# Output-column split of the expert combine, the last expert's tail and the final layer norm

A Trainium2 kernel in Tile, reviewed for correctness before it was run.

## The reference

~~~python
import jax, jax.numpy as jnp
from jax import lax
import numpy as np
D_MODEL = 1024
BATCH = 1
SEQ = 256
DEPTH = 1
HEAD_DIM = 64
SWA_Q_HEADS = 8
SWA_KV_HEADS = 2
SWA_GROUP = SWA_Q_HEADS // SWA_KV_HEADS
WINDOW = 128
FOX_HEADS = 8
Q_BLOCK = 128
N_EXPERTS = 32
TOP_K = 4
D_FF = D_MODEL
SWIGLU_LIMIT = 7.0
SWIGLU_ALPHA = 1.702
EXPERT_BLOCK = 256
LN_EPS = 1e-5
DEEPNORM_ALPHA = (2.0 * DEPTH) ** 0.25
DEEPNORM_BETA = (8.0 * DEPTH) ** -0.25
SWA_Q_W = SWA_Q_HEADS * HEAD_DIM
SWA_KV_W = SWA_KV_HEADS * HEAD_DIM
FOX_W = FOX_HEADS * HEAD_DIM
IN_SPLITS = (SWA_Q_W, SWA_KV_W, SWA_KV_W, FOX_W, FOX_W, FOX_W, FOX_HEADS, D_MODEL, D_MODEL)
IN_WIDTH = sum(IN_SPLITS)
kernel_name = 'hybrid_swa_sink_fox_moe_deepnorm'
def _alibi_slopes(n):
    return jnp.asarray(2.0 ** (-8.0 * np.arange(1, n + 1) / n), dtype=jnp.float32)
def _layer_norm(x, g, b):
    xf = x.astype(jnp.float32)
    mu = jnp.mean(xf, axis=-1, keepdims=True)
    var = jnp.mean(jnp.square(xf - mu), axis=-1, keepdims=True)
    y = (xf - mu) * lax.rsqrt(var + LN_EPS) * g.astype(jnp.float32) + b.astype(jnp.float32)
    return y.astype(x.dtype)
def _sliding_window_sink_attention(q, k, v, sink):
    B, S = q.shape[0], q.shape[1]
    nb = S // WINDOW
    qb = q.reshape(B, nb, WINDOW, SWA_KV_HEADS, SWA_GROUP, HEAD_DIM)
    def with_prev(t):
        tb = t.reshape(B, nb, WINDOW, SWA_KV_HEADS, HEAD_DIM)
        prev = jnp.pad(tb[:, :-1], ((0, 0), (1, 0), (0, 0), (0, 0), (0, 0)))
        return jnp.concatenate([prev, tb], axis=2)
    kx, vx = with_prev(k), with_prev(v)
    scores = jnp.einsum('bnqkgd,bnskd->bnkgqs', qb, kx).astype(jnp.float32) * (HEAD_DIM ** -0.5)
    qi = jnp.arange(WINDOW)[:, None]
    sj = jnp.arange(2 * WINDOW)[None, :]
    dist = qi + WINDOW - sj
    key_pos = jnp.arange(nb)[:, None, None] * WINDOW - WINDOW + sj[None]
    valid = (dist >= 0) & (dist < WINDOW) & (key_pos >= 0)
    slopes = _alibi_slopes(SWA_Q_HEADS).reshape(SWA_KV_HEADS, SWA_GROUP)
    scores = scores - slopes[:, :, None, None] * dist.astype(jnp.float32)
    scores = jnp.where(valid[None, :, None, None], scores, -jnp.inf)
    sink_col = jnp.broadcast_to(sink.astype(jnp.float32)[None, None, :, :, None, None], scores.shape[:-1] + (1,))
    probs = jax.nn.softmax(jnp.concatenate([scores, sink_col], axis=-1), axis=-1)[..., :-1]
    out = jnp.einsum('bnkgqs,bnskd->bnqkgd', probs.astype(v.dtype), vx)
    return out.reshape(B, S, SWA_Q_W)
def _forgetting_attention(q, k, v, log_f):
    B, S = q.shape[0], q.shape[1]
    nb = S // Q_BLOCK
    c = jnp.cumsum(log_f, axis=1)
    c_keys = jnp.transpose(c, (0, 2, 1))
    key_pos = jnp.arange(S)
    qs = jnp.swapaxes(q.reshape(B, nb, Q_BLOCK, FOX_HEADS, HEAD_DIM), 0, 1)
    cs = jnp.swapaxes(c.reshape(B, nb, Q_BLOCK, FOX_HEADS), 0, 1)
    def block(args):
        qb, cb, i = args
        s = jnp.einsum('bqhd,bshd->bhqs', qb, k).astype(jnp.float32) * (HEAD_DIM ** -0.5)
        s = s + jnp.transpose(cb, (0, 2, 1))[..., None] - c_keys[:, :, None, :]
        q_pos = i * Q_BLOCK + jnp.arange(Q_BLOCK)
        s = jnp.where(key_pos[None, :] <= q_pos[:, None], s, -jnp.inf)
        p = jax.nn.softmax(s, axis=-1)
        return jnp.einsum('bhqs,bshd->bqhd', p.astype(v.dtype), v)
    out = lax.map(block, (qs, cs, jnp.arange(nb, dtype=jnp.int32)))
    return jnp.swapaxes(out, 0, 1).reshape(B, S, FOX_W)
def _moe(x, w_router, b_router, w_gate_up, b_gate_up, w_down, b_down):
    B, S, D = x.shape
    N = B * S
    NK = N * TOP_K
    xt = x.reshape(N, D)
    logits = (xt @ w_router + b_router).astype(jnp.float32)
    top_val, top_idx = lax.top_k(logits, TOP_K)
    gates = jax.nn.softmax(top_val, axis=-1)
    flat_e = top_idx.reshape(-1)
    flat_tok = jnp.arange(NK, dtype=jnp.int32) // TOP_K
    flat_w = gates.reshape(-1)
    order = jnp.argsort(flat_e)
    sorted_e = flat_e[order]
    counts = jnp.bincount(flat_e, length=N_EXPERTS)
    padded = ((counts + EXPERT_BLOCK - 1) // EXPERT_BLOCK) * EXPERT_BLOCK
    ends = jnp.cumsum(padded)
    starts = ends - padded
    count_starts = jnp.cumsum(counts) - counts
    rank = jnp.arange(NK, dtype=jnp.int32) - count_starts[sorted_e]
    slot = starts[sorted_e] + rank
    R = ((NK + EXPERT_BLOCK - 1) // EXPERT_BLOCK) * EXPERT_BLOCK + N_EXPERTS * EXPERT_BLOCK
    n_blocks = R // EXPERT_BLOCK
    slot_tok = jnp.zeros((R,), jnp.int32).at[slot].set(flat_tok[order])
    slot_w = jnp.zeros((R,), jnp.float32).at[slot].set(flat_w[order])
    block_e = jnp.minimum(jnp.searchsorted(ends, jnp.arange(n_blocks) * EXPERT_BLOCK, side='right'), N_EXPERTS - 1)
    xs = xt[slot_tok].reshape(n_blocks, EXPERT_BLOCK, D)
    def expert_block(args):
        xb, e = args
        h = xb @ w_gate_up[e] + b_gate_up[e]
        gate, up = h[:, :D_FF], h[:, D_FF:]
        gate = jnp.minimum(gate, SWIGLU_LIMIT)
        up = jnp.clip(up, -SWIGLU_LIMIT, SWIGLU_LIMIT)
        act = gate * jax.nn.sigmoid(gate * SWIGLU_ALPHA) * (up + 1.0)
        return act @ w_down[e] + b_down[e]
    ys = lax.map(expert_block, (xs, block_e)).reshape(R, D)
    out = jnp.zeros((N, D), ys.dtype).at[slot_tok].add(ys * slot_w[:, None].astype(ys.dtype))
    return out.reshape(B, S, D)
def setup_inputs(seed: int = 0) -> dict:
    key = jax.random.key(seed)
    ks = jax.random.split(key, 20)
    beta = DEEPNORM_BETA
    def dense(k, shape, fan_in, scale=1.0):
        return jax.random.normal(k, shape, jnp.float32) * (scale * fan_in ** -0.5)
    kin = jax.random.split(ks[0], len(IN_SPLITS))
    in_scales = (1.0, 1.0, beta, 1.0, 1.0, beta, 1.0, 1.0, 1.0)
    w_in = jnp.concatenate([dense(kin[i], (DEPTH, D_MODEL, w), D_MODEL, in_scales[i]) for i, w in enumerate(IN_SPLITS)], axis=-1)
    return {
        'x': jax.random.normal(ks[1], (BATCH, SEQ, D_MODEL), jnp.float32),
        'w_in': w_in,
        'b_forget': 2.0 + 4.0 * jax.random.uniform(ks[2], (DEPTH, FOX_HEADS), jnp.float32),
        'sink': 0.5 * jax.random.normal(ks[3], (DEPTH, SWA_KV_HEADS, SWA_GROUP), jnp.float32),
        'w_proj_swa': dense(ks[4], (DEPTH, SWA_Q_W, D_MODEL), SWA_Q_W, beta),
        'w_proj_fox': dense(ks[5], (DEPTH, FOX_W, D_MODEL), FOX_W, beta),
        'w_out': dense(ks[6], (DEPTH, D_MODEL, D_MODEL), D_MODEL, beta),
        'ln1_g': 1.0 + 0.02 * jax.random.normal(ks[7], (DEPTH, D_MODEL), jnp.float32),
        'ln1_b': 0.02 * jax.random.normal(ks[8], (DEPTH, D_MODEL), jnp.float32),
        'w_router': dense(ks[9], (DEPTH, D_MODEL, N_EXPERTS), D_MODEL),
        'b_router': 0.01 * jax.random.normal(ks[10], (DEPTH, N_EXPERTS), jnp.float32),
        'w_gate_up': dense(ks[11], (DEPTH, N_EXPERTS, D_MODEL, 2 * D_FF), D_MODEL, beta),
        'b_gate_up': 0.01 * jax.random.normal(ks[12], (DEPTH, N_EXPERTS, 2 * D_FF), jnp.float32),
        'w_down': dense(ks[13], (DEPTH, N_EXPERTS, D_FF, D_MODEL), D_FF, beta),
        'b_down': 0.01 * jax.random.normal(ks[14], (DEPTH, N_EXPERTS, D_MODEL), jnp.float32),
        'ln2_g': 1.0 + 0.02 * jax.random.normal(ks[15], (DEPTH, D_MODEL), jnp.float32),
        'ln2_b': 0.02 * jax.random.normal(ks[16], (DEPTH, D_MODEL), jnp.float32),
    }
def reference(x, w_in, b_forget, sink, w_proj_swa, w_proj_fox, w_out, ln1_g, ln1_b, w_router, b_router, w_gate_up, b_gate_up, w_down, b_down, ln2_g, ln2_b):
    B, S, _ = x.shape
    split_points = [int(p) for p in np.cumsum(IN_SPLITS)[:-1]]
    h = x
    for layer in range(DEPTH):
        proj = h @ w_in[layer]
        qa, ka, va, qf, kf, vf, fl, ga, gf = jnp.split(proj, split_points, axis=-1)
        ya = _sliding_window_sink_attention(
            qa.reshape(B, S, SWA_KV_HEADS, SWA_GROUP, HEAD_DIM),
            ka.reshape(B, S, SWA_KV_HEADS, HEAD_DIM),
            va.reshape(B, S, SWA_KV_HEADS, HEAD_DIM),
            sink[layer]) @ w_proj_swa[layer]
        log_f = jax.nn.log_sigmoid(fl.astype(jnp.float32) + b_forget[layer].astype(jnp.float32))
        yf = _forgetting_attention(
            qf.reshape(B, S, FOX_HEADS, HEAD_DIM),
            kf.reshape(B, S, FOX_HEADS, HEAD_DIM),
            vf.reshape(B, S, FOX_HEADS, HEAD_DIM),
            log_f) @ w_proj_fox[layer]
        mix = jax.nn.sigmoid(ga) * ya + jax.nn.sigmoid(gf) * yf
        h = _layer_norm(DEEPNORM_ALPHA * h + mix @ w_out[layer], ln1_g[layer], ln1_b[layer])
        m = _moe(h, w_router[layer], b_router[layer], w_gate_up[layer], b_gate_up[layer], w_down[layer], b_down[layer])
        h = _layer_norm(DEEPNORM_ALPHA * h + m, ln2_g[layer], ln2_b[layer])
    return h
_drawn_inputs = setup_inputs
def setup_inputs(seed=0):
    import zlib
    import numpy as np
    out = dict(_drawn_inputs(seed))
    spreads = {}
    factors = {'b_forget': 41.224,
     'sink': 24.195,
     'b_router': 6.54,
     'b_gate_up': 26.253,
     'b_down': 8.0,
     'ln2_g': 8.11,
     'ln2_b': 8.14}
    for name, (base, spread) in spreads.items():
        noise = np.random.default_rng([zlib.crc32(name.encode()), seed]).standard_normal(out[name].shape)
        drawn = base * np.exp(spread * noise) if base else spread * noise
        out[name] = __import__('jax').numpy.asarray(drawn.astype(out[name].dtype))
    for name, factor in factors.items():
        out[name] = (out[name] * factor).astype(out[name].dtype)
    return out
~~~

## The kernel before

This version failed with a data race:

~~~text
PsumBankConflict: PSUM bank conflict (core 0): PE WRITE(acc01_2200) and the earlier PE WRITE(acc01_2200) both use PSUM bank 5, partitions 0-31, and nothing orders them: the earlier instruction is PE instruction #1486 and engine PE is only synchronized with PE instructions through #1452. PSUM collision: two Tensor Engine matmuls from different row tiles (stationary operands at SBUF partitions 64 and 0, tiling mode 64x128) write the same PSUM bank quadrant (partitions 0-127 and 0-127) without ordering. The PE array runs different row tiles of one tiling mode concurrently; on trn2 this is NRT error 1004 (PSUM_COLLISION) at 4 or more fp32 columns per matmul and silently wrong sums at 1-2 columns. Order the two with a semaphore wait, or put them on different banks. (neuron-cc's scheduler fences such pairs, in a pass concourse does not run; Tile serializes the accesses to each PSUM bank.)
Prior Instruction I-2510 :  PE Matmult wait:S[DVE_49]>=324 out=[dt.float32@acc01_2200_set+256:[[512, 128], [1, 256]]] in=[dt.float32@D_sb_2464_set+33024:[[512, 64], [1, 256]], dt.float32@GT_2291_set+16384:[[256, 64], [1, 128]]] start_tensor_calc=True stop_tensor_calc=False tile_size=(64, 128) tile_position=(64, 0) 
Current Instruction I-2511 :  PE Matmult out=[dt.float32@acc01_2200_set:[[512, 128], [1, 256]]] in=[dt.float32@D_sb_2464_set+256:[[512, 64], [1, 256]], dt.float32@GT_2291_set:[[256, 64], [1, 128]]] start_tensor_calc=False stop_tensor_calc=False tile_size=(64, 128) tile_position=(0, 0) 
~~~

Parts that the change does not touch are left out, as marked.

~~~python
import math
from contextlib import ExitStack
import numpy as np
import concourse.bass as bass
import concourse.tile as tile
from concourse import mybir
from concourse.bass import ds
F32 = mybir.dt.float32
F32R = mybir.dt.float32r
I32 = mybir.dt.int32
AF = mybir.ActivationFunctionType
OP = mybir.AluOpType
AX = mybir.AxisListType
ET = mybir.EngineType
PSUM = bass.MemoryType.PSUM
P = 128
D = 1024
T = 256
NE = 32
CAP = 64
NEXTRA = T // CAP - 1
NSLOT = 16
OVER = 12
REST = 10
SMALL = 20
EPS = 1e-5
ALPHA = 2.0 ** 0.25
BIG = 1.0e30
QA, KA, VA, QF, KF, VF, FL, GA, GF, WIN = 0, 512, 640, 768, 1280, 1792, 2304, 2312, 3336, 4360
def layer(tc, x, w_in, b_forget, sink, w_proj_swa, w_proj_fox, w_out, ln1_g, ln1_b, w_router, b_router,
# ... lines 31 to 33 left out
    w_gate_up, w_down = w_gate_up[0], w_down[0]
    pe, act, dve, pool, sp = nc.tensor, nc.scalar, nc.vector, nc.gpsimd, nc.sync
    def row_bcast(ap, n):
        return bass.AP(tensor=ap.tensor, offset=ap.offset, ap=[[0, P], [1, n]])
    with ExitStack() as ctx:
        per = ctx.enter_context(tc.tile_pool(name="per", bufs=1))
        slot_of = [4, 5, 1, 0, 7, 8, 2, 3, 9, 6]
        small = ExitStack()
        slots = {i: small.enter_context(tc.tile_pool(name=f"slot{i}", bufs=1, side="right")) for i in reversed(slot_of)}
        ctx.enter_context(tc.manual_schedule())
        def slot_tile(i, dt=F32):
            return slots[i].tile([P, 4096], dt, name="w", tag="w")
        h_perm = per.tile([P, 2, 8, P], F32, name="h_perm")
        ident = per.tile([P, P], F32, name="ident")
        bT = per.tile([P, 8, 2, NE], F32, name="bT")
        iota_s = per.tile([P, CAP], F32, name="iota_s")
        posm = per.tile([P, 2, NE], F32, name="posm")
        gate = per.tile([P, 2, NE], F32, name="gate")
        novf = per.tile([1, 1], I32, name="novf")
        oexp = per.tile([1, NSLOT], I32, name="oexp")
        ooff = per.tile([P, NSLOT], F32, name="ooff")
        cnt = per.tile([P, NE], F32, name="cnt")
        ones = per.tile([P, P], F32, name="ones")
        eps = per.tile([P, 1], F32, name="eps")
        gcol = per.tile([P, 2, 8], F32, name="gcol")
        warm = per.tile([P, 1], F32, name="warm")
        tri = per.tile([P, P], F32, name="tri")
        alpha_i = per.tile([P, P], F32, name="alpha_i")
        gb = per.tile([P, 2, D], F32, name="gb")
        top = per.tile([P, 2, 8], F32, name="top")
        mask = per.tile([P, 2, NE], F32, name="mask")
        sel = per.tile([P, 2, 4, NE], F32, name="sel")
        def carve(tl, state, shape):
# ... lines 67 to 71 left out
            if len(shape) > 1:
                v = v.rearrange("p (" + " ".join(names) + ") -> p " + " ".join(names),
                                **{k: s for k, s in zip(names, shape)})
            return v
        flip = [0]
        def evac(dst, src, scale=None):
            flip[0] ^= 1
            if flip[0]:
                act.activation(dst, src, AF.Copy, scale=1.0 if scale is None else scale)
            elif scale is None:
                dve.tensor_copy(dst, src)
            else:
                dve.tensor_scalar(dst, src, scale, None, op0=OP.mult)
        def table(func):
            act.activation(warm, eps, func)
        def split(hi, lo, src):
            act.activation(hi, src, AF.Copy)
            dve.tensor_tensor(lo, src, hi.bitcast(F32), op=OP.subtract)
        items = [("G", 0, q) for q in range(4)]
        for e in range(1, NE - 1):
            items += [("G", e, q) for q in range(4)] + [("D", e - 1, q) for q in range(2)]
        items += [("D", NE - 2, q) for q in range(2)] + [(k, NE - 1, q) for k, n in (("G", 4), ("D", 2)) for q in range(n)]
        where, nxt, big = {}, [0], []
        def fetch(kind, e, q, r, n=1):
            src, m = (w_gate_up, 2) if kind == "G" else (w_down, 4)
            src = src[e].rearrange("a (p c) n -> p (a c) n", c=8)[:, m * q:m * q + m * n, :]
            sp.dma_start(r.rearrange("p (c n) -> p c n", c=m * n), src)
        def fetch_last(r):
            src, dst = w_down[NE - 1].rearrange("(p c) n -> p c n", c=8), r.rearrange("p (c n) -> p c n", c=8)
            for c0 in (0, 2, 4):
                sp.dma_start(dst[:, c0:c0 + 2], src[:, c0:c0 + 2])
            src, dst = [a.rearrange("p c (k h n) -> p c k h n", k=2, h=2) for a in (src, dst)]
            for h, c0, c1 in ((0, 6, 8), (1, 6, 7), (1, 7, 8)):
                for c in range(c0, c1):
                    sp.dma_start(dst[:, c, :, h], src[:, c, :, h])
        def big_tile():
            return big[nxt[0] // 2 % 5].tile([P, 2 * 4096], F32, name="ww", tag="ww")
        def load_next(n=1):
            while n > 0 and nxt[0] < len(items):
                i = nxt[0]
                kind, e, q = items[i]
                if i < SMALL:
                    where[kind, e, q] = slot_tile(slot_of[i % 10])
                    fetch(kind, slice(e, e + 1), q, where[kind, e, q])
                    m = 1
                else:
                    if not big:
                        small.close()
                        for u in reversed(range(5)):
                            big.append(ctx.enter_context(tc.tile_pool(name=f"two{u}", bufs=1, side="right")))
                        big.reverse()
                    r = big_tile()
                    where[kind, e] = r
                    for a in range(2):
                        where[kind, e, q + a] = r[:, 4096 * a:4096 * a + 4096]
                    if i + 2 < len(items):
                        fetch(kind, slice(e, e + 1), q, r, 2)
                    else:
                        fetch_last(r)
# ... lines 131 to 148 left out
        with tc.tile_pool(name="hd", bufs=1) as hd:
            x_sb = hd.tile([P, 2, D], F32, name="x_sb")
            for t in range(2):
                sp.dma_start(x_sb[:, t], x[t * P:(t + 1) * P])
            wr = hd.tile([P, 8, NE], F32, name="wr")
            brt = hd.tile([P, NE], F32, name="brt")
            lnr = hd.tile([16, P], F32, name="lnr")
            SUBS = [[(KA, 128)], [(VA, 128), (FL, 8)], [(QA, 128), (QA + 256, 128)], [(QA + 128, 128), (QA + 384, 128)]]
            SUBS += [[(n0, 256)] for b in (QF, KF, VF, GA, GA + 512, GF, GF + 512) for n0 in (b, b + 256)]
            waits = [raw[:, 0:2048], raw[:, 2048:4096], s8[:, 2048:4096]]
            raws = {}
            def load_in(i):
# ... lines 161 to 163 left out
                o = 0
                for n0, m in SUBS[i]:
                    dst = r[:, 8 * o:8 * (o + m)].rearrange("p (c n) -> p c n", n=m)
                    sp.dma_start(dst, w_in_v[:, :, n0:n0 + m])
                    raws[i].append(dst)
                    o += m
            p2_ctx = ExitStack()
            with ExitStack() as at_ctx:
                at_pool = ExitStack()
                at = at_pool.enter_context(tc.tile_pool(name="at", bufs=1))
                pjp = at_ctx.enter_context(tc.tile_pool(name="pj", bufs=2, space=PSUM))
                scp = at_ctx.enter_context(tc.tile_pool(name="sc", bufs=3, space=PSUM))
                tpp = at_ctx.enter_context(tc.tile_pool(name="tp", bufs=3, space=PSUM))
                for i in range(3):
                    load_in(i)
                jp = kf[:, 0, :P].bitcast(I32)
                pool.iota(jp, pattern=[[1, P]], base=0, channel_multiplier=-1)
                dve.tensor_scalar(ident, jp, 0.0, None, op0=OP.is_equal)
                dve.tensor_scalar(alpha_i, ident, ALPHA, None, op0=OP.mult)
                pool.iota(iota_s, pattern=[[1, CAP]], base=1, channel_multiplier=0,
                          allow_small_or_imprecise_dtypes=True)
                dve.memset(eps, EPS)
                pool.memset(ones, 1.0)
                bfb = at.tile([P, 8], F32, name="bfb")
                sp.dma_start(bfb, row_bcast(b_forget, 8))
                snk = at.tile([P, 8], F32, name="snk")
                sp.dma_start(snk, row_bcast(sink, 8))
                dve.tensor_scalar(tri, jp, 0.0, None, op0=OP.is_ge)
                neg1 = at.tile([P, P], F32R, name="neg1")
                act.activation(neg1, ones, AF.Copy, scale=-1.0)
                odd = at.tile([P, 2], F32, name="odd")
                bgu = s8[:2 * NE, 0:1024]
                for k in range(2):
                    sp.dma_start(bgu[NE * k:NE * k + NE], b_gate_up[0][:, 1024 * k:1024 * k + 1024])
                v = at.tile([P, 2, 640], F32, name="v")
                cau = at.tile([P, 2, P], F32, name="cau")
                swa = at.tile([P, 3, P], F32, name="swa")
                dve.tensor_scalar(cau[:, 1], jp, 0.0, -BIG, op0=OP.is_gt, op1=OP.mult)
                dve.tensor_scalar(swa[:, 1], jp, 0.0, BIG, op0=OP.is_le, op1=OP.mult)
                tmp = cau[:, 0]
                dve.tensor_scalar(tmp, jp, -1.0, None, op0=OP.mult)
                for b in (0, 2):
                    dve.tensor_sub(swa[:, b], tmp, cau[:, 1])
                dve.scalar_tensor_tensor(swa[:, 1], tmp, float(P), swa[:, 1], op0=OP.add, op1=OP.add)
                dve.memset(cau[:, 0], 0.0)
                dve.tensor_reduce(odd[:, 0:1], ident[:, 1::2], axis=AX.X, op=OP.add)
                dve.tensor_reduce(odd[:, 1:2], ident[:, 0::2], axis=AX.X, op=OP.add)
                LF = at.tile([P, 2, 2, P], F32, name="S", bufs=2)
                pool.memset(LF, 0.0)
                x_v = x_sb.rearrange("p t (i c) -> p t c i", c=8)
                def turn_x(t, c0):
                    pt = (tpp if t else pjp).tile([P, 4, P], F32, name="tp" if t else "pj")
# ... lines 216 to 240 left out
                def projT(i, dst, scale=None):
                    hi, lo = hls[i]
                    n = hi.shape[2] // P
                    pt = pjp.tile([P, 2, T], F32, name="pj")
# ... lines 245 to 251 left out
                def projN(i, dst):
                    hi, lo = hls[i]
                    n = hi.shape[2]
                    pt = pjp.tile([P, 2, 256], F32, name="pj")
# ... lines 256 to 263 left out
                fl = at.tile([P, 2, 8], F32, name="fl")
# ... lines 265 to 275 left out
                lf = at.tile([P, 2, 8], F32, name="lf")
                z, az, e1, u1, ln_u, d1, m1 = [at.tile([P, 2, 8], F32, name=f"lf{i}") for i in range(7)]
# ... lines 278 to 293 left out
                cum = at.tile([P, 2, 384], F32R, name="cum")
                cq = at.tile([P, 2, 8], F32, name="cq")
                def cums():
                    pt = tpp.tile([P, 2, T], F32, name="tp")
# ... lines 298 to 301 left out
                    hi = at.tile([P, 2, T], F32R, name="S", bufs=2)
                    act.activation(hi, pt, AF.Copy)
                    even = hi.bitcast(F32)
                    lo = at.tile([P, 2, T], F32, name="PT")
# ... lines 306 to 310 left out
                    pq = tpp.tile([P, 2, 8], F32, name="tp")
# ... lines 312 to 319 left out
                nsnk = at.tile([P, 8], F32, name="nsnk")
                dve.tensor_scalar(nsnk, snk, -1.0, None, op0=OP.mult)
                st, PTs = {}, {}
                PTb.append(at.tile([P, 2, 384], F32, name="PT"))
                def scores(i):
# ... lines 325 to 327 left out
                    sc = [scp.tile([P, 384], F32, name="sc") for _ in range(2)]
# ... lines 329 to 338 left out
                    S = at.tile([P, 2, 384], F32, name="S", bufs=2)
                    mx = at.tile([P, 2, 2], F32, name="mx", bufs=2)
                    sm = at.tile([P, 2, 2], F32, name="sm", bufs=2)
# ... lines 342 to 361 left out
                    if not fox:
                        es = at.tile([P, 2, 2], F32, name="es", bufs=2)
# ... lines 364 to 372 left out
                def transposes(i):
                    S, PT = st[i], PTb[i % 2]
                    for s in range(2):
                        pt = tpp.tile([P, 384], F32, name="tp")
# ... lines 377 to 380 left out
                def pv(i):
                    fox, j = divmod(i, 4)
                    PT = PTs[i]
                    yt = tpp.tile([P, T], F32, name="tp")
# ... lines 385 to 391 left out
                def split_u(u):
# ... lines 393 to 402 left out
                    else:
                        w_r = p2.tile([P, 2, 512], F32R, name="w_r", bufs=5)
# ... lines 405 to 408 left out
                for i in range(10):
# ... lines 410 to 421 left out
                    if i == 0:
                        pt = tpp.tile([P, 8, 2 * NE], F32, name="tp")
# ... lines 424 to 446 left out
                    if i == 8:
                        at_pool.close()
                        p2 = p2_ctx.enter_context(tc.tile_pool(name="p2", bufs=1))
# ... lines 450 to 457 left out
            xp = ctx.enter_context(tc.tile_pool(name="xp", bufs=2, space=PSUM))
            gp = ctx.enter_context(tc.tile_pool(name="gp", bufs=2, space=PSUM))
            accp = ctx.enter_context(tc.tile_pool(name="acc", bufs=1, space=PSUM))
            def acc_tiles():
                return [[accp.tile([P, 512], F32, name=f"acc{t}{k}") for k in range(2)] for t in range(2)]
            wb = hd.tile([P, 8, NE], F32, name="wb")
            gnat = hd.tile([P, 2, 8], F32, name="gnat")
            sums = hd.tile([P, 2, NE], F32, name="sums")
            lower = acc_tiles()
            banks = {(0, n0): lower[n0 // 2][n0 % 2] for n0 in range(4)}
            for i in range(2):
                banks[1, i] = gp.tile([P, 512], F32, name="G")
                banks[1, 2 + i] = xp.tile([P, 512], F32, name="X")
            def mix_lo(n0):
                ns = slice(2 * n0, 2 * n0 + 2)
                dve.tensor_tensor(xl[:, ns], raw_f[:, ns], xh[:, ns].bitcast(F32), op=OP.subtract)
# ... lines 474 to 500 left out
            mv = hd.tile([P, 2, 2], F32, name="mv")
            stt = [hd.tile([P, 2, 6], F32, name=f"stt{t}") for t in range(2)]
            rs = hd.tile([P, 2], F32, name="rs")
            nm = hd.tile([P, 2], F32, name="nm")
            OH0 = hd.tile([P, 2, 2, CAP], F32, name="OH0")
            tix = hd.tile([P, 2, 8], mybir.dt.uint32, name="tix")
            iota_e = hd.tile([P, NE], F32, name="iota_e")
            lgN = hd.tile([P, 2, NE], F32, name="lgN")
            shf = hd.tile([P, 2, NE], F32, name="shf")
# ... lines 510 to 532 left out
            def turn(t, k, eng):
                pt = gp.tile([P, 4, P], F32, name="G")
                for c in range(4):
                    pe.transpose(pt[:, c, :], r[:, t, (4 * k + c) * P:(4 * k + c + 1) * P], ident)
                hT[t, k] = p2.tile([P, 4, P], F32, name="hT", bufs=2)
# ... lines 538 to 542 left out
            def logits(t, k):
                if k == 0:
                    lg[t] = accp.tile([P, NE], F32, name="acc00")
# ... lines 546 to 555 left out
            def positions(t):
                pt = accp.tile([P, NE], F32, name="acc01")
# ... lines 558 to 567 left out
            for c in range(4):
# ... lines 569 to 572 left out
                if c == 0:
                    pt = gp.tile([P, 16], F32, name="G")
# ... lines 575 to 580 left out
                if c == 2:
                    pt = gp.tile([P, 2 * NE], F32, name="G")
# ... lines 583 to 610 left out
            pg = [xp.tile([P, 4, 2 * CAP], F32, name="X") for _ in range(2)]
# ... lines 612 to 626 left out
        with tc.tile_pool(name="mo", bufs=1) as mo:
            b_dn = mo.tile([NE, D], F32, name="rows")
            act.dma_start(b_dn, b_down[0])
            mo.tile([P, 8, P], F32, name="G_sb")
            for _ in range(2):
                mo.tile([P, 4, 2, CAP], F32, name="tb", bufs=2)
            xTs, GTs, aTs, Ds = {}, {}, {}, {}
            NB = NEXTRA * NE
            lst = mo.tile([P, 2, NSLOT], F32, name="lst")
            def overflow_list():
                w = mo.tile([P, 5, NB], F32, name="aT", bufs=2)
                incl, ovf, hit, num = w[:, 0], w[:, 1], w[:, 2], w[:, 3:5]
                nth = mo.tile([P, 1], F32, name="nth")
                found = mo.tile([P, 2], F32, name="found")
                pool.iota(nth, pattern=[[0, 1]], base=1, channel_multiplier=1, allow_small_or_imprecise_dtypes=True)
                pool.iota(num[:, 0], pattern=[[0, NEXTRA], [1, NE]], base=0, channel_multiplier=0,
                          allow_small_or_imprecise_dtypes=True)
                pool.iota(num[:, 1], pattern=[[CAP, NEXTRA], [0, NE]], base=CAP, channel_multiplier=0,
                          allow_small_or_imprecise_dtypes=True)
                for b in range(NEXTRA):
                    dve.tensor_scalar(ovf[:, NE * b:NE * b + NE], cnt, float(CAP * (b + 1)), None, op0=OP.is_gt)
                dve.tensor_tensor_scan(incl, ones[:, :NB], ovf, 0.0, op0=OP.mult, op1=OP.add)
                dve.tensor_copy(novf, incl[0:1, NB - 1:NB])
                dve.scalar_tensor_tensor(hit, incl, nth, ovf, op0=OP.is_equal, op1=OP.mult)
                dve.tensor_mul(num, num, hit[:, None, :].to_broadcast([P, 2, NB]))
                dve.tensor_reduce(found, num, axis=AX.X, op=OP.add)
                shp = [P, 2, NSLOT]
                dve.tensor_tensor(lst, ident[:, None, :NSLOT].to_broadcast(shp), found[:, :, None].to_broadcast(shp),
                                  op=OP.mult)
            def overflow_offsets():
                pt = xp.tile([P, 2, NSLOT], F32, name="X")
                pe.matmul(pt, ones, lst, start=True, stop=True)
                dve.tensor_copy(oexp, pt[0:1, 0])
                act.activation(ooff, pt[:, 1], AF.Copy)
            def onehot(g):
                OH = mo.tile([P, 2, 2, CAP], F32, name="OH")
                shp = [P, 2, 2, CAP]
                dve.tensor_tensor(OH, iota_s[:, None, None, :].to_broadcast(shp),
                                  posm[:, :, 2 * g:2 * g + 2, None].to_broadcast(shp), op=OP.is_equal)
                return OH
            def gather(g, OH, c0):
                if c0 == 0:
                    xTs[g] = mo.tile([P, 8, 2, CAP], F32, name="xTe", bufs=2)
                pt = xp.tile([P, 4, 2 * CAP], F32, name="X")
                for c in range(4):
                    for t in range(2):
                        pe.matmul(pt[:, c, :], h_perm[:, t, c0 + c, :], OH[:, t].rearrange("p a s -> p (a s)"),
                                  start=t == 0, stop=t == 1)
                dve.tensor_copy(xTs[g][:, c0:c0 + 4].rearrange("p c a s -> p c (a s)"), pt)
            def weighted(pos, gcol):
                OHg = mo.tile([P, 2, 2, CAP], F32, name="OHg")
                for t in range(2):
                    dve.tensor_scalar(OHg[:, t], iota_s[:, None, :].to_broadcast([P, 2, CAP]), pos[:, t],
                                      gcol[:, t], op0=OP.is_equal, op1=OP.mult)
                return OHg
            def scatter(OHg):
                GT = mo.tile([P, T], F32, name="GT", bufs=2)
                pt = xp.tile([P, T], F32, name="X")
                for t in range(2):
                    pe.transpose(pt[:, t * P:(t + 1) * P], OHg[:, t].rearrange("p k s -> p (k s)"), ident)
                act.activation(GT, pt, AF.Copy)
                return GT
            def up_proj(xT_e, weights):
                G = [gp.tile([P, 512], F32, name="G") for _ in range(2)]
                for c in range(8):
                    if c % 2 == 0:
                        w = weights("G", c // 2).rearrange("p (c n) -> p c n", c=2)
                    for hf in range(2):
                        for k in range(2):
                            n0 = k * 1024 + hf * 512
                            pe.matmul(G[hf][64 * k:64 * k + 64, :], xT_e[:, c, :], w[:, c % 2, n0:n0 + 512],
                                      start=c == 0, stop=c == 7)
                G_sb = mo.tile([P, 8, P], F32, name="G_sb")
                for hf in range(2):
                    dst = G_sb.rearrange("q c p -> q p c")[:, 64 * hf:64 * hf + 64]
                    src = G[hf].rearrange("q (p c) -> q p c", c=8)
                    if hf:
                        dve.tensor_copy(dst, src)
                    else:
                        act.activation(dst, src, AF.Copy)
                return G_sb
            def swiglu(G_sb, bias):
                aT = mo.tile([P, 8, CAP], F32, name="aT", bufs=2)
                for c0 in (0, 4):
                    pt = xp.tile([P, 4, 2, CAP], F32, name="X")
                    for c in range(4):
                        pe.transpose(pt[:, c].rearrange("p k s -> p (k s)"), G_sb[:, c0 + c, :], ident)
                    tb = mo.tile([P, 4, 2, CAP], F32, name="tb", bufs=2)
                    sg = mo.tile([P, 4, CAP], F32, name="sg", bufs=2)
                    dve.tensor_tensor(tb, pt, bias[:, c0:c0 + 4, :, None].to_broadcast([P, 4, 2, CAP]), op=OP.add)
                    dve.tensor_scalar(tb, tb, 7.0, None, op0=OP.min)
                    act.activation(sg, tb[:, :, 0, :], AF.Sigmoid, scale=1.702)
                    dve.tensor_scalar(tb[:, :, 1, :], tb[:, :, 1, :], -7.0, 1.0, op0=OP.max, op1=OP.add)
                    dve.tensor_mul(tb[:, :, 1, :], tb[:, :, 1, :], tb[:, :, 0, :])
                    dve.tensor_mul(aT[:, c0:c0 + 4], tb[:, :, 1, :], sg)
                return aT
            def down(aT, weights):
                pt = xp.tile([P, 512], F32, name="X")
                for c in range(8):
                    if c % 4 == 0:
                        w = weights("D", c // 4).rearrange("p (c n) -> p c n", c=4)
                    for k in range(2):
                        pe.matmul(pt[64 * k:64 * k + 64, :], aT[:, c, :], w[:, c % 4, k * 512:(k + 1) * 512],
                                  start=c == 0, stop=c == 7)
                return pt
            def halves(pt):
                D_sb = mo.tile([P, 512], F32, name="D_sb")
                act.activation(D_sb[:, :256], pt[:, :256], AF.Copy)
                dve.tensor_copy(D_sb[:, 256:], pt[:, 256:])
                return D_sb
            def combine(GT, D_sb, first=False):
                for t in range(2):
                    for k, h in ((0, 0), (1, 1), (0, 1), (1, 0)):
                        r = slice(64 * k, 64 * k + 64)
                        pe.matmul(acc[t][h][:, 256 * k:256 * k + 256], GT[r, t * P:(t + 1) * P],
                                  D_sb[r, 256 * h:256 * h + 256], start=first and k == h, stop=False)
            def quarters(ap, h):
                return ap.rearrange("p (k h n) -> p k h n", k=2, h=2)[:, :, h]
            def overflow():
                w2 = big_tile()
                ws = [w2[:, 4096 * i:4096 * i + 4096] for i in range(2)]
                with tc.For_i(0, n_ov, 1) as i:
                    e = nc.values_load(oexp[0:1, ds(i, 1)], engines=(ET.SP, ET.DVE), min_val=0, max_val=NE - 1)
                    def weights(kind, q):
                        fetch(kind, ds(e, 1), q, ws[q % 2])
                        return ws[q % 2]
                    pos = mo.tile([P, 2, 1], F32, name="opos")
                    gcol = mo.tile([P, 2, 1], F32, name="ogate")
                    bcol = mo.tile([P, 8, 2], F32, name="obias")
                    dve.tensor_tensor(pos, posm[:, :, ds(e, 1)], ooff[:, None, ds(i, 1)].to_broadcast([P, 2, 1]),
                                      op=OP.subtract)
                    dve.tensor_copy(gcol, gate[:, :, ds(e, 1)])
                    dve.tensor_copy(bcol[:, :, :, None], bT[:, :, :, ds(e, 1)])
                    OH = mo.tile([P, 2, CAP], F32, name="sg", bufs=2)
                    xT_e = mo.tile([P, 8, P], F32, name="G_sb")[:, :, :CAP]
                    for t in range(2):
                        dve.tensor_scalar(OH[:, t], iota_s, pos[:, t], None, op0=OP.is_equal)
                    pt = xp.tile([P, 8, CAP], F32, name="X")
                    for c in range(8):
                        for t in range(2):
                            pe.matmul(pt[:, c, :], h_perm[:, t, c, :], OH[:, t], start=t == 0, stop=t == 1)
                    dve.tensor_copy(xT_e, pt)
                    aT = swiglu(up_proj(xT_e, weights), bcol)
                    GT = scatter(weighted(pos, gcol))
                    combine(GT, halves(down(aT, weights)))
            def ln2_rows(rows):
                for a in range(2):
                    for k in range(2):
                        cs = slice(512 * k, 512 * k + 512)
                        pt = xp.tile([P, 512], F32, name="X")
                        pe.matmul(pt, ones[NE * a:NE * a + 1, :], rows[NE * a:NE * a + 1, cs], start=True, stop=True)
                        act.activation(gb[:, a, cs], pt, AF.Copy)
            xTs[0] = mo.tile([P, 8, 2, CAP], F32, name="xTe", bufs=2)
            for c in range(8):
                dst, src = xTs[0][:, c].rearrange("p a s -> p (a s)"), pg[c // 4][:, c % 4]
                if c < 4:
                    dve.tensor_scalar(dst, src, gcol[:, 0, c:c + 1], gcol[:, 1, c:c + 1], op0=OP.mult, op1=OP.add)
                else:
                    act.activation(dst, src, AF.Identity, scale=gcol[:, 0, c:c + 1], bias=gcol[:, 1, c:c + 1])
            gx = mo.tile([P, 2, 4], F32, name="gx")
            gs = mo.tile([P, 2], F32, name="gs")
            for t in range(2):
                dve.tensor_scalar(gx[:, t], top[:, t, :4], top[:, t, 0:1], None, op0=OP.subtract)
                act.activation(gx[:, t], gx[:, t], AF.Exp, accum_out=gs[:, t:t + 1])
            table(AF.Sigmoid)
            dve.reciprocal(gs, gs)
            for t in range(2):
                dve.tensor_scalar(gx[:, t], gx[:, t], gs[:, t:t + 1], None, op0=OP.mult)
                dve.tensor_mul(sel[:, t], sel[:, t], gx[:, t, :, None].to_broadcast([P, 4, NE]))
                dve.tensor_reduce(gate[:, t], sel[:, t].rearrange("p k e -> p e k"), axis=AX.X, op=OP.add)
            for a, op in ((0, OP.mult), (1, OP.add)):
                for t in range(2):
                    dve.tensor_tensor(h_perm[:, t], h_perm[:, t], gb[:, a].rearrange("p (i c) -> p c i", c=8), op=op)
            last = NE - 1
            hv = h_perm.rearrange("p t c (k h i) -> p t k h i c", k=2, h=2)
            for e in range(NE):
                g = e // 2
                OHg = weighted(posm[:, :, e:e + 1], gate[:, :, e:e + 1])
                if e % 2 == 0 and e + 2 <= last:
                    OH = onehot(g + 1)
                G_sb = up_proj(xTs[g][:, :, e % 2, :], lambda kind, q: where[kind, e, q])
                load_next({2: 0, 3: 10, OVER: 2}.get(e, 4))
                if 1 < e < last and e != OVER + 1:
                    combine(GTs[e - 2], Ds[e - 2], e == 2)
                if e == REST + 1:
                    ln2_rows(rows)
                if e == REST:
                    pt = xp.tile([P, T], F32, name="X")
                    for t in range(2):
                        pe.transpose(pt[:NE, t * P:(t + 1) * P], gate[:, t], ident)
                    gateT = mo.tile([NE, T], F32, name="sg", bufs=2)
                    act.activation(gateT, pt[:NE], AF.Copy)
                    for t in range(2):
                        for k in range(2):
                            pe.matmul(acc[t][k], alpha_i, hv[:, t, :, k], start=False, stop=False)
                    for t in range(2):
                        for k in range(2):
                            pe.matmul(acc[t][k], gateT[:, t * P:(t + 1) * P], quarters(b_dn, k),
                                      start=False, stop=False)
                    rows = mo.tile([NE + 1, D], F32, name="rows")
                    act.dma_start(rows[0:1], ln2_g)
                    act.dma_start(rows[NE:], ln2_b)
                GTs[e] = scatter(OHg)
                if 2 * (g + 1) <= last:
                    gather(g + 1, OH, 4 * (e % 2))
                aTs[e] = swiglu(G_sb, bT[:, :, :, e])
                if e == last:
                    table(AF.Sqrt)
                if 0 < e < last:
                    pt = down(aTs[e - 1], lambda kind, q: where[kind, e - 1, q])
                    load_next(0 if e == 2 else 2)
                    Ds[e - 1] = halves(pt)
                if e == last - 1:
                    pt = down(aTs[e], lambda kind, q: where[kind, e, q])
                    combine(GTs[e - 1], Ds[e - 1])
                    combine(GTs[e], halves(pt))
                if e == 0:
                    pt = xp.tile([P, NE], F32, name="X")
                    for t in range(2):
                        pe.matmul(pt, ones, mask[:, t], start=t == 0, stop=t == 1)
                    act.activation(cnt, pt, AF.Copy)
                    overflow_list()
                if e == OVER:
                    overflow_offsets()
                    combine(GTs[e - 1], Ds[e - 1])
                    n_ov = nc.values_load(novf, min_val=0, max_val=NSLOT - 1)
                    with tc.If(n_ov > 0):
# ... lines 854 to 856 left out
            mv = mo.tile([P, 2, 2], F32, name="mv2")
            rs = mo.tile([P, 2], F32, name="rs2")
            nm = mo.tile([P, 1], F32, name="nm2")
            stt = mo.tile([P, 2, 2, 6], F32, name="stt2")
            def stats(t, h):
                dve.bn_stats(stt[:, t, h], acc[t][h])
                if h == 1:
                    dve.bn_aggr(mv[:, t], stt[:, t])
                    act.activation(rs[:, t:t + 1], mv[:, t, 1:2], AF.Sqrt, bias=eps)
            wv = where["D", last].rearrange("p (c k h n) -> p c k h n", c=8, k=2, h=2)
            pt = [xp.tile([P, 256], F32, name="X") for _ in range(2)]
            D_sb = mo.tile([P, 2, 256], F32, name="D_sb")
            def last_down(h, c0, c1):
                for c in range(c0, c1):
                    for k in range(2):
                        pe.matmul(pt[h][64 * k:64 * k + 64], aTs[last][:, c, :], wv[:, c, k, h], start=c == 0, stop=c == 7)
            def last_combine(h):
                act.activation(D_sb[:, h, :128], pt[h][:, :128], AF.Copy)
                dve.tensor_copy(D_sb[:, h, 128:], pt[h][:, 128:])
                for t, k in ((0, 0), (1, 1), (0, 1), (1, 0)):
                    r = slice(64 * k, 64 * k + 64)
                    pe.matmul(acc[t][h][:, 256 * k:256 * k + 256], GTs[last][r, t * P:(t + 1) * P], D_sb[r, h],
                              start=False, stop=k != t)
                for t in range(2):
                    stats(t, h)
            for c in (0, 2, 4):
                for h in range(2):
                    last_down(h, c, c + 2)
            last_down(0, 6, 8)
            last_combine(0)
            last_down(1, 6, 8)
            last_combine(1)
            yv = [[quarters(y[:, t], h) for h in range(2)] for t in range(2)]
            gv, bv = [[quarters(gb[:, a], h) for h in range(2)] for a in range(2)]
            av = [[acc[t][h].rearrange("p (k n) -> p k n", k=2) for h in range(2)] for t in range(2)]
            def store(t, h, eng):
                eng.dma_start(quarters(out[t * P:(t + 1) * P], h), yv[t][h])
            def scaled(t, h):
                dve.scalar_tensor_tensor(yv[t][h], av[t][h], mv[:, t, 0:1], gv[h], op0=OP.subtract, op1=OP.mult)
            def shifted(t, h):
                dve.scalar_tensor_tensor(yv[t][h], yv[t][h], rs[:, t:t + 1], bv[h], op0=OP.mult, op1=OP.add)
                store(t, h, sp)
            dve.reciprocal(rs[:, 0:1], rs[:, 0:1])
            dve.scalar_tensor_tensor(nm, mv[:, 0, 0:1], -1.0, rs[:, 0:1], op0=OP.mult, op1=OP.mult)
            act.activation(yv[0][1], av[0][1], AF.Identity, bias=nm, scale=rs[:, 0:1])
            for a, op in ((gv, OP.mult), (bv, OP.add)):
                pool.tensor_tensor(yv[0][1], yv[0][1], a[1], op=op)
            scaled(0, 0)
            dve.reciprocal(rs[:, 1:2], rs[:, 1:2])
            shifted(0, 0)
            for h in range(2):
                scaled(1, h)
                shifted(1, h)
            store(0, 1, act)
_INS = ['x', 'w_in', 'b_forget', 'sink', 'w_proj_swa', 'w_proj_fox', 'w_out', 'ln1_g', 'ln1_b', 'w_router', 'b_router',
        'w_gate_up', 'b_gate_up', 'w_down', 'b_down', 'ln2_g', 'ln2_b']
_OUTS = [((1, T, D), 'float32')]
def kernel(**inputs):
# ... lines 915 to 918 left out
    from concourse.bass_utils import run_bass_kernel_spmd as _run
    nc = _bacc.Bacc("TRN2", target_bir_lowering=False, num_devices=1, dynamic_dma_scratch_size=1024)
    arrays, args = {}, []
    for name in _INS:
        a = _np.ascontiguousarray(inputs[name])
        arrays[f"in_{name}_dram"] = a
        args.append(nc.dram_tensor(f"in_{name}_dram", a.shape, _mybir.dt.from_np(a.dtype), kind="ExternalInput").ap())
    for i, (shape, dtype) in enumerate(_OUTS):
        dt = _mybir.dt.from_np(_np.dtype(dtype))
        args.append(nc.dram_tensor(f"out_{i}_dram", shape, dt, kind="ExternalOutput").ap())
    with _tile.TileContext(nc) as tc:
        layer(tc, *args)
    r = _run(nc, [arrays], core_ids=[0])
    return r.results[0]["out_0_dram"]
~~~

## The change

Each accumulator bank is to hold 512 consecutive output columns, and during the main loop a given 64-row half of the PE array always feeds the same bank. The last expert's down projection is computed per 512-column half. Its result is copied into both partition halves of a new tile `D2`, so the two token blocks can be combined from different row tiles into different banks. The final weight DMAs, statistics, normalisation and stores follow the same contiguous column halves.

~~~diff
--- before.py
+++ after.py
@@ -99,12 +99,11 @@
         def fetch_last(r):
             src, dst = w_down[NE - 1].rearrange("(p c) n -> p c n", c=8), r.rearrange("p (c n) -> p c n", c=8)
             for c0 in (0, 2, 4):
                 sp.dma_start(dst[:, c0:c0 + 2], src[:, c0:c0 + 2])
-            src, dst = [a.rearrange("p c (k h n) -> p c k h n", k=2, h=2) for a in (src, dst)]
-            for h, c0, c1 in ((0, 6, 8), (1, 6, 7), (1, 7, 8)):
-                for c in range(c0, c1):
-                    sp.dma_start(dst[:, c, :, h], src[:, c, :, h])
+            for k, c0, c1 in ((0, 6, 8), (1, 6, 7), (1, 7, 8)):
+                ks = slice(512 * k, 512 * k + 512)
+                sp.dma_start(dst[:, c0:c1, ks], src[:, c0:c1, ks])
         def big_tile():
             return big[nxt[0] // 2 % 5].tile([P, 2 * 4096], F32, name="ww", tag="ww")
         def load_next(n=1):
             while n > 0 and nxt[0] < len(items):
@@ -735,14 +734,11 @@
                 dve.tensor_copy(D_sb[:, 256:], pt[:, 256:])
                 return D_sb
             def combine(GT, D_sb, first=False):
                 for t in range(2):
-                    for k, h in ((0, 0), (1, 1), (0, 1), (1, 0)):
+                    for k in range(2):
                         r = slice(64 * k, 64 * k + 64)
-                        pe.matmul(acc[t][h][:, 256 * k:256 * k + 256], GT[r, t * P:(t + 1) * P],
-                                  D_sb[r, 256 * h:256 * h + 256], start=first and k == h, stop=False)
-            def quarters(ap, h):
-                return ap.rearrange("p (k h n) -> p k h n", k=2, h=2)[:, :, h]
+                        pe.matmul(acc[t][k], GT[r, t * P:(t + 1) * P], D_sb[r, :], start=first, stop=False)
             def overflow():
                 w2 = big_tile()
                 ws = [w2[:, 4096 * i:4096 * i + 4096] for i in range(2)]
                 with tc.For_i(0, n_ov, 1) as i:
@@ -797,9 +793,9 @@
             for a, op in ((0, OP.mult), (1, OP.add)):
                 for t in range(2):
                     dve.tensor_tensor(h_perm[:, t], h_perm[:, t], gb[:, a].rearrange("p (i c) -> p c i", c=8), op=op)
             last = NE - 1
-            hv = h_perm.rearrange("p t c (k h i) -> p t k h i c", k=2, h=2)
+            hv = h_perm.rearrange("p t c i -> p t i c")
             for e in range(NE):
                 g = e // 2
                 OHg = weighted(posm[:, :, e:e + 1], gate[:, :, e:e + 1])
                 if e % 2 == 0 and e + 2 <= last:
@@ -817,12 +813,12 @@
                     gateT = mo.tile([NE, T], F32, name="sg", bufs=2)
                     act.activation(gateT, pt[:NE], AF.Copy)
                     for t in range(2):
                         for k in range(2):
-                            pe.matmul(acc[t][k], alpha_i, hv[:, t, :, k], start=False, stop=False)
+                            pe.matmul(acc[t][k], alpha_i, hv[:, t, 64 * k:64 * k + 64, :], start=False, stop=False)
                     for t in range(2):
                         for k in range(2):
-                            pe.matmul(acc[t][k], gateT[:, t * P:(t + 1) * P], quarters(b_dn, k),
+                            pe.matmul(acc[t][k], gateT[:, t * P:(t + 1) * P], b_dn[:, k * 512:(k + 1) * 512],
                                       start=False, stop=False)
                     rows = mo.tile([NE + 1, D], F32, name="rows")
                     act.dma_start(rows[0:1], ln2_g)
                     act.dma_start(rows[NE:], ln2_b)
@@ -857,58 +853,59 @@
             mv = mo.tile([P, 2, 2], F32, name="mv2")
             rs = mo.tile([P, 2], F32, name="rs2")
             nm = mo.tile([P, 1], F32, name="nm2")
             stt = mo.tile([P, 2, 2, 6], F32, name="stt2")
-            def stats(t, h):
-                dve.bn_stats(stt[:, t, h], acc[t][h])
-                if h == 1:
+            cs = [slice(512 * k, 512 * k + 512) for k in range(2)]
+            def stats(t, k):
+                dve.bn_stats(stt[:, t, k], acc[t][k])
+                if k == 1:
                     dve.bn_aggr(mv[:, t], stt[:, t])
                     act.activation(rs[:, t:t + 1], mv[:, t, 1:2], AF.Sqrt, bias=eps)
-            wv = where["D", last].rearrange("p (c k h n) -> p c k h n", c=8, k=2, h=2)
+            wv = where["D", last].rearrange("p (c n) -> p c n", c=8)
             pt = [xp.tile([P, 256], F32, name="X") for _ in range(2)]
-            D_sb = mo.tile([P, 2, 256], F32, name="D_sb")
-            def last_down(h, c0, c1):
+            def last_down(k, c0, c1):
                 for c in range(c0, c1):
-                    for k in range(2):
-                        pe.matmul(pt[h][64 * k:64 * k + 64], aTs[last][:, c, :], wv[:, c, k, h], start=c == 0, stop=c == 7)
-            def last_combine(h):
-                act.activation(D_sb[:, h, :128], pt[h][:, :128], AF.Copy)
-                dve.tensor_copy(D_sb[:, h, 128:], pt[h][:, 128:])
-                for t, k in ((0, 0), (1, 1), (0, 1), (1, 0)):
-                    r = slice(64 * k, 64 * k + 64)
-                    pe.matmul(acc[t][h][:, 256 * k:256 * k + 256], GTs[last][r, t * P:(t + 1) * P], D_sb[r, h],
-                              start=False, stop=k != t)
+                    for j in range(2):
+                        n0 = 512 * k + 256 * j
+                        pe.matmul(pt[k][64 * j:64 * j + 64], aTs[last][:, c, :], wv[:, c, n0:n0 + 256],
+                                  start=c == 0, stop=c == 7)
+            def last_combine(k):
+                D2 = mo.tile([P, 512], F32, name="D2", bufs=2)
+                for r in (slice(0, 64), slice(64, P)):
+                    act.activation(D2[r, :256], pt[k][:64], AF.Copy)
+                    dve.tensor_copy(D2[r, 256:], pt[k][64:])
                 for t in range(2):
-                    stats(t, h)
+                    r = slice(64 * t, 64 * t + 64)
+                    pe.matmul(acc[t][k], GTs[last][r, t * P:(t + 1) * P], D2[r], start=False, stop=True)
+                for t in range(2):
+                    stats(t, k)
             for c in (0, 2, 4):
-                for h in range(2):
-                    last_down(h, c, c + 2)
+                for k in range(2):
+                    last_down(k, c, c + 2)
             last_down(0, 6, 8)
+            last_down(1, 6, 7)
             last_combine(0)
-            last_down(1, 6, 8)
+            last_down(1, 7, 8)
             last_combine(1)
-            yv = [[quarters(y[:, t], h) for h in range(2)] for t in range(2)]
-            gv, bv = [[quarters(gb[:, a], h) for h in range(2)] for a in range(2)]
-            av = [[acc[t][h].rearrange("p (k n) -> p k n", k=2) for h in range(2)] for t in range(2)]
-            def store(t, h, eng):
-                eng.dma_start(quarters(out[t * P:(t + 1) * P], h), yv[t][h])
-            def scaled(t, h):
-                dve.scalar_tensor_tensor(yv[t][h], av[t][h], mv[:, t, 0:1], gv[h], op0=OP.subtract, op1=OP.mult)
-            def shifted(t, h):
-                dve.scalar_tensor_tensor(yv[t][h], yv[t][h], rs[:, t:t + 1], bv[h], op0=OP.mult, op1=OP.add)
-                store(t, h, sp)
+            def scaled(t, k):
+                dve.scalar_tensor_tensor(y[:, t, cs[k]], acc[t][k], mv[:, t, 0:1], gb[:, 0, cs[k]],
+                                         op0=OP.subtract, op1=OP.mult)
+            def shifted(t, k):
+                dve.scalar_tensor_tensor(y[:, t, cs[k]], y[:, t, cs[k]], rs[:, t:t + 1], gb[:, 1, cs[k]],
+                                         op0=OP.mult, op1=OP.add)
+                sp.dma_start(out[t * P:(t + 1) * P, cs[k]], y[:, t, cs[k]])
             dve.reciprocal(rs[:, 0:1], rs[:, 0:1])
             dve.scalar_tensor_tensor(nm, mv[:, 0, 0:1], -1.0, rs[:, 0:1], op0=OP.mult, op1=OP.mult)
-            act.activation(yv[0][1], av[0][1], AF.Identity, bias=nm, scale=rs[:, 0:1])
-            for a, op in ((gv, OP.mult), (bv, OP.add)):
-                pool.tensor_tensor(yv[0][1], yv[0][1], a[1], op=op)
+            act.activation(y[:, 0, cs[1]], acc[0][1], AF.Identity, bias=nm, scale=rs[:, 0:1])
+            for a, op in ((0, OP.mult), (1, OP.add)):
+                pool.tensor_tensor(y[:, 0, cs[1]], y[:, 0, cs[1]], gb[:, a, cs[1]], op=op)
             scaled(0, 0)
             dve.reciprocal(rs[:, 1:2], rs[:, 1:2])
             shifted(0, 0)
-            for h in range(2):
-                scaled(1, h)
-                shifted(1, h)
-            store(0, 1, act)
+            for k in range(2):
+                scaled(1, k)
+                shifted(1, k)
+            act.dma_start(out[0:P, cs[1]], y[:, 0, cs[1]])
 _INS = ['x', 'w_in', 'b_forget', 'sink', 'w_proj_swa', 'w_proj_fox', 'w_out', 'ln1_g', 'ln1_b', 'w_router', 'b_router',
         'w_gate_up', 'b_gate_up', 'w_down', 'b_down', 'ln2_g', 'ln2_b']
 _OUTS = [((1, T, D), 'float32')]
 def kernel(**inputs):
~~~

## The check

The check is the build for the chip, then a run in the instruction-level simulator with its race detector on. The run must end, and the outputs must be finite and agree with the reference within bounds. The ways it can end:

A. it passes
B. a data race: two accesses to the same memory (SBUF, PSUM or DRAM) that nothing orders, a PSUM bank conflict among them
C. a semaphore race: a wait that different increments can meet, or an increment or clear that is not ordered with a wait and can change what the wait sees
D. deadlock or hang: instructions wait on each other for ever, whether the build finds the cycle, the simulator stops, or the run times out
E. NaN or inf turns up in an output or on the way
F. wrong values: finite, but they differ from the reference by more than the check allows
G. a read of memory that was never written or still holds another tile's data, or an access out of bounds
H. the build refuses the kernel: no space, an operand or instruction that the hardware rules do not allow, or a check of the builder such as low-precision accumulation
I. the chip stops the program with an error

## The review, before the run

**1. Row tiles per PSUM bank (the old failure).** `combine` now issues `pe.matmul(acc[t][k], GT[r, ...], D_sb[r, :], start=first, ...)` with `r = 64k..64k+63`.
- From `combine`, `acc[t][0]` is only ever written from row tile 0 and `acc[t][1]` only from row tile 64. This holds over every trip, including the back-to-back combines at `e == last - 1` and those in `overflow()`.
- The four matmuls of one call go to four different banks. `start` comes once per bank, on a matmul covering all 512 columns.
- The `alpha_i` (K=128) and `gateT` (K=32) matmuls write the same banks in other tiling modes. The reported conflict concerns row tiles of one mode.

**2. The tail changes the mapping.** `last_combine` uses `r = 64t..`, so `acc[0][1]` is written from row 0 after row 64, and `acc[1][0]` from row 64 after row 0.
- Each of these matmuls reads `D2[r]`, which ACT and DVE fill from `pt[k]`. Those copies wait for `last_down(k, ...)`, which follows the last `combine` in PE order.
- PE is therefore synchronized, through ACT/DVE, past every earlier write of those banks.
- Within one call, `acc[0][k]` and `acc[1][k]` are different banks.

**3. Values in the tail.**
- `pt[k]` rows 64j+s hold slot s, columns 512k+256j onward. The copies put `pt[k][:64]` in `D2[r, :256]` and `pt[k][64:]` in `D2[r, 256:]`, for both `r`. Each half of `D2` is thus the full 64×512 block.
- `GT` has the same one-hot in both halves because `weighted` broadcasts `iota_s` over the 2, so `r = 64t` selects correctly.
- Each bank gets one final matmul with `stop=True`.

**4. Copies that cross partitions.** ACT reads PSUM 0–63 and also writes SBUF 64–127; DVE does the reverse.
- All starts are 0 or 64 with 64 lanes.
- Each instruction has one tensor input, so the two-SBUF-inputs quadrant hang does not arise.
- ACT and DVE read different quadrants of the bank, which the Trainium skill's PSUM page allows at the same time.
- This is the least trusted place, since no visible line shifts partitions this way.

**5. SBUF space.** `D2` is a new tag of 2 × 2048 B.
- `mo` was about 33,344 B per partition and becomes about 37,440 B.
- In the earlier phase `hd` (about 13,152 B) plus `p2` (five `w_r` of 4096 B and two `hT` of 2048 B) comes to about 37,728 B. That sits over the same `per` pool and the same 160 KiB of weight slots.
- That phase already built, so `D2` fits by about 288 B against a layout known to be accepted. The absolute total is about 224,288 B of 229,376 B, less the 1024 B scratch.

**6. Last weight load.** Pairs `c` 0–5 arrive whole. Then come c6–7 of columns 0–511, c6 of columns 512–1023, and c7 of columns 512–1023. All 8×1024 elements are written once, and `last_down(0,6,8)`, `(1,6,7)`, `(1,7,8)` read matching regions.

**7. Bias and residual matmuls.** `h_perm[p,t,c,i]` holds column 8i+c. `hv[:, t, 64k:64k+64, :]` therefore streams columns 512k..512k+511 in order, 64×8 = 512. `b_dn[:, k*512:(k+1)*512]` matches.

**8. Slots.** `xp` has two buffers and the tail takes exactly two. `D2` has two for two calls. `GT` has two: GTs[31] reuses the slot of GTs[29], combined at e=30. Single-buffer `D_sb` is rewritten only after the previous combine in program order. No slot cycle is visible.

**9. Normalisation and stores.**
- `bn_stats` reads 512 columns per bank, and `bn_aggr` joins two equal groups.
- `gb` and `y` slices use the same `cs[k]` as the accumulator.
- The four output DMAs cover disjoint rectangles.
- The ACT read of `acc[0][1]` and the DVE read of `acc[0][0]` are in different banks.
- The removed `quarters` has no remaining visible use.

**10. Uninitialised reads.** `pt[k]` is written on all 128 partitions × 256 columns and `D2` on all 128 × 512 before use.

Chances: A 86%, B 5%, C 1%, D 1%, E 1%, F 2%, G 1%, H 3%, I 0%.

Forecast: A.

## The result

The version passed the check.

## Why

**The conflict of the earlier run is gone from the main loop.**
- The old `combine` walked `((0, 0), (1, 1), (0, 1), (1, 0))`. Its second and third matmuls both wrote `acc[0][1]`, from partitions 64 and then 0, back to back on PE.
- The printed pair matches: `tile_position=(64, 0)` at column offset 256, then `tile_position=(0, 0)` at offset 0. `start_tensor_calc=True` can come only from the call made with `e == 2`.
- The new line is `pe.matmul(acc[t][k], GT[r, t * P:(t + 1) * P], D_sb[r, :], start=first, stop=False)`, with `r` starting at `64 * k`. From `combine`, bank `acc[t][0]` sees only row tile 0, and `acc[t][1]` only row tile 64.
- This holds on every trip, between successive calls, and in the overflow loop, without needing a wait.
- The same line sets `start` once per bank, over all 512 columns.

**The tail changes the mapping and relies on a dependency.**
- `last_combine` uses `slice(64 * t, 64 * t + 64)`. So `acc[0][1]` passes from row tile 64 to row tile 0, and `acc[1][0]` from 0 to 64.
- Each matmul reads `D2[r]`. ACT and DVE fill it from `pt[k]`, and those copies need the `c == 7` matmuls of `last_down(k, ...)`.
- PE issues those matmuls after the last `combine`, so waiting for `D2` also covers every earlier write of the two banks.
- Within one call, `acc[0][k]` and `acc[1][k]` are different banks.
- A slip that breaks it: issue expert 30's `combine` after `last_down(0, 6, 8)`. The wait then no longer covers its write of `acc[1][0]` from row 0, and the old report can return (not run).

**The numbers agree.**
- `pt[k]` rows `64*j` onward hold columns `512*k + 256*j` onward. Both halves of `D2` receive the whole 64×512 block, and each matmul contracts one half.
- `GT` holds the same weighted one-hot in both halves, so `r = 64t` picks the right slots. Contracting all 128 rows would count expert 31 twice (not run).
- `h_perm` holds column 8i+c at `[c, i]`. Thus `hv[:, t, 64 * k:64 * k + 64, :]` streams columns 512k to 512k+511, matching `b_dn[:, k * 512:(k + 1) * 512]`.
- Each expert is combined once: e-2 in the ordinary trips, 11 at `OVER`, 29 and 30 at `e == last - 1`, and 31 in the tail.

**Space and reuse.**
- `D2` adds 4096 B per partition, and the build accepted it. Its two buffers serve exactly two calls, so it is never rewritten.
- `GTs[31]` takes the slot of `GTs[29]`, whose reader comes earlier on PE.

**Not settled by the evidence.**
- Only the earlier failure and this pass are shown, so no part of the rewrite is isolated.
- Nothing shows whether `n_ov > 0`, so the overflow body may not have executed.
- The `alpha_i` and `gateT` matmuls write the same banks with K=128 and K=32. The message names conflicts "of one tiling mode", and the pass is the only run shown to get that far.
- Whether ACT and DVE actually overlap while reading one `pt[k]` bank, or are serialized, is not shown.

## On a chip

The simulator accepted copies that read PSUM partitions 0–63 and write SBUF partitions 64–127, and the reverse; no page or run shown confirms that partition shift on a chip. If ACT and DVE overlap on one `pt[k]` bank, they read different quadrants, a case the Trainium skill's PSUM page reports as measured clean on trn2. The order of the row tiles on each accumulator bank rests on the code and on the simulator's race detector; no chip run is shown.

## The review in hindsight

The review was right, and two steps decided it. The first listed the writers of each accumulator bank by row tile and found that `combine` ties `acc[t][k]` to rows `64k` throughout the main loop. The second noticed that the tail switches to rows `64t`, and then closed that by following `D2` back through the ACT and DVE copies to `last_down`, which lies after the last `combine` on PE. Stopping after the first step would have left the real risk unexamined.

The distrust of the partition-shifting copies was fair, since no visible line does the same; the pass settles it for the simulator only.

Two places were closed a little lightly. For the `alpha_i` and `gateT` matmuls the review leaned on the wording of the message, "of one tiling mode", without looking for a wait. The 288 B margin and the absolute total both count only the visible tiles, while lines are left out, among them the one that defines `y`.

## What to carry to other kernels

When a change re-maps work over halves of the PE array, list for every PSUM bank which row tile writes it, in issue order and across calls. Give a bank one row tile where possible. Where the tile must change between two matmuls of one tiling mode that write one bank and quadrant, find a wait that proves the earlier write has finished, such as an operand built by another engine from a later PE result, or use an explicit drain. Program order on PE did not satisfy the check in the failed run, and the Trainium skill's PSUM page says two writes from different row tiles of one tiling mode to one bank and quadrant, if not kept apart, collide or give wrong sums.
